# A change to a kernel

A Trainium2 kernel in raw Bass. Each change is traced through the code before it is run; then its result is given, and at the end why.

## The inputs

From the reference program:

~~~python
D_MODEL = 1024
BATCH = 1
SEQ = 256
DEPTH = 1
LRU_WIDTH = 1024
LRU_HEADS = 16
LRU_HEAD_DIM = LRU_WIDTH // LRU_HEADS
LRU_CONV = 4
LRU_C = 8.0
HYENA_WIDTH = 1024
HYENA_ORDER = 2
HYENA_CONV = 3
FILTER_EMB = 33
FILTER_BANDS = (FILTER_EMB - 1) // 2
FILTER_HIDDEN = 64
DECAY_FAST = 0.3
DECAY_SLOW = 1.5
DECAY_TARGET = 1e-2
N_BRANCHES = 2
IN_COLS = 2 * LRU_WIDTH + (HYENA_ORDER + 1) * HYENA_WIDTH + N_BRANCHES * D_MODEL
N_EXPERTS = 16
CAPACITY_FACTOR = 2
D_FF_EXPERT = 2 * D_MODEL
EPS = 1e-6
DEPTH_2 = 2
CHUNK = 64
N_MEM = 256
HEAD_DIM = 64
A_HEADS = 6
A_WIDTH = A_HEADS * HEAD_DIM
A_DECAY_LORA = 32
A_ICLR_LORA = 32
A_VRES_LORA = 32
A_GATE_LORA = 64
A_GN_EPS = 64e-5
A_PROJ = 3 * A_WIDTH + A_DECAY_LORA + A_ICLR_LORA + A_GATE_LORA
B_HEADS = 6
B_WIDTH = B_HEADS * HEAD_DIM
B_PREV_CHUNKS = 8
B_BAND = (B_PREV_CHUNKS + 1) * CHUNK
REL_MAX = 256
N_REL = CHUNK - 1 + REL_MAX + 1
C_GROUPS = 4
C_GROUP_DIM = 64
C_WIDTH = C_GROUPS * C_GROUP_DIM
X_HEADS = 4
def setup_inputs(seed=0):
    out = dict(first_inputs(seed))
    for name, value in second_inputs(seed + 1).items():
        if name != "x":
            out[name + "_2"] = value
    return out
def setup_inputs(seed=0):
    import zlib
    import numpy as np
    out = dict(_drawn_inputs(seed))
    spreads = {}
    factors = {'g_mix': 3.905,
     'lru_b_r': 8.0,
     'lru_b_i': 8.0,
     'conv_b_b': 8.0,
     'filt_b1': 5.806,
     'filt_b2': 2.816,
     'filt_freq': 8.0,
     'g_ffn': 3.399,
     'g_final': 4.459,
     'a_k_k_2': 8.0,
     'a_gn_b_2': 6.207,
     'b_q_gain_2': 5.756,
     'b_k_gain_2': 5.164,
     'norm_cross_2': 4.269,
     'norm_mem_2': 2.908,
     'x_q_gain_2': 4.378,
     'x_k_gain_2': 4.433}
    for name, (base, spread) in spreads.items():
        noise = np.random.default_rng([zlib.crc32(name.encode()), seed]).standard_normal(out[name].shape)
        drawn = base * np.exp(spread * noise) if base else spread * noise
        out[name] = __import__('jax').numpy.asarray(drawn.astype(out[name].dtype))
    for name, factor in factors.items():
        out[name] = (out[name] * factor).astype(out[name].dtype)
    return out
~~~

## The kernel

This version passes the check below. Parts that the changes do not touch are left out, as marked.

~~~python
import math
from contextlib import ExitStack
import numpy as np
import concourse.bass as bass
from concourse import mybir
F32 = mybir.dt.float32
F32R = mybir.dt.float32r
ALU = mybir.AluOpType
ACT = mybir.ActivationFunctionType
AXX = mybir.AxisListType.X
P = 128
T = 256
TT = T // P
D = 1024
KD = D // P
SLOT = 2048
RING = 4
ERING = 16
# ... lines 19 to 24 left out
FSTEPS = FF // 256
AW = 384
HP = AW // P
# ... lines 28 to 33 stand in the diff
def param_columns():
    cols, at = {}, 0
    sizes = [("g_mix", 8), ("conv_a_w", 32), ("conv_a_b", 8), ("lru_b_r", 16), ("lru_b_i", 16),
# ... lines 37 to 50 left out
    cols, at = {}, 0
# ... lines 52 to 95 left out
    tt = np.linspace(0.0, 1.0, T, dtype=f4)[:, None]
# ... lines 97 to 102 left out
def stream_plan():
    plan = []
    for part, first, count in (("a_x", 0, 4), ("hy_v", 8, 4), ("hy_x1", 12, 4), ("hy_x2", 16, 4),
                               ("a_gate", 4, 4), ("gates", 20, 8)):
        plan += [(part, i, "w_in", first + i) for i in range(count)]
    for part in ("w_a_out", "w_b_out", "w_o"):
        plan += [(part, i, part, i) for i in range(4)]
    moe = len(plan)
    after = []
# ... lines 112 to 126 left out
class Banks:
    def __init__(self, plan, banks, sems):
        self.banks, self.sems, self.reader, self.count, self.at = banks, sems, [], [], {}
        seen = {"act": 0, "dve": 0, None: 0}
        for g, (key, reader) in enumerate(plan):
# ... lines 132 to 136 left out
    def bank(self, key):
        return self.banks[self.at[key] % 4]
    def was_read(self, eng, key):
        g = self.at[key]
        eng.wait_ge(self.sems[self.reader[g]], self.count[g])
    def claim(self, pe, key):
        g = self.at[key]
        assert g == self.next, (key, g, self.next)
        self.next += 1
        if g >= 4 and self.reader[g - 4]:
            pe.wait_ge(self.sems[self.reader[g - 4]], self.count[g - 4])
        return self.banks[g % 4]
def dense_plan():
    plan = []
    for part, count, reader in (("a_x", 4, "dve"), ("hy_v", 4, "dve"), ("hy_x1", 4, "dve"), ("hy_x2", 4, "dve"),
                                ("a_gate", 4, "act"), ("gates", 8, "act"),
                                ("w_a_out", 4, "dve"), ("w_b_out", 4, "dve"), ("w_o", 4, "dve")):
        plan += [((part, i), reader) for i in range(count)]
    plan += [(("moe", i), None) for i in range(4)]
    def ffn(l, which):
        for f in range(FSTEPS):
            plan.append(((which, l, "gate", f), "dve"))
# ... lines 159 to 166 stand in the diff
def small_plan():
    plan = []
    def add(reader, *key):
        plan.append((key, reader))
    add("act", "norm", "g_mix")
    for part in ("v", "x1"):
# ... lines 173 to 197 left out
    for tt in range(TT):
# ... lines 199 to 203 left out
    for l in range(LAYERS):
# ... lines 205 to 224 left out
                add("act", "lora", l, kind, i)
        if l:
# ... lines 227 to 249 stand in the diff
        add("act", "norm", f"norm_cross{l}")
        add("act", "xnorm", l, "q", 0)
# ... lines 252 to 262 left out
def program(nc, A, out):
    ctx = ExitStack()
    with ctx:
# ... lines 266 to 272 left out
        def S(name):
            if name not in sems:
                sems[name] = ctx.enter_context(nc.semaphore(name))
            return sems[name]
        PCOL, npc = param_columns()
        CCOL, ncc = constant_columns()
        par = sb("par", [P, npc])
        con = sb("con", [P, ncc])
        ring = [sb(f"ring{i}", [P, SLOT]) for i in range(RING)]
        x = sb("x", [P, KD, T])
        sq = sb("sq", [P, KD, T])
# ... lines 284 to 292 left out
        scr, halves = shared("scr", SCR, [("halves", [P, 2 * KD * T])])
        ctx.enter_context(nc.sbuf_tensor("scr_rest", [P, SCR - 2 * KD * T], F32))
        psd = [ctx.enter_context(nc.psum_tensor(f"psd{i}", [P, 512], F32)) for i in range(4)]
        psx = [ctx.enter_context(nc.psum_tensor(f"psx{i}", [P, 512], F32)) for i in range(4)]
        def at(kib, *shape, parts=P):
            n = math.prod(shape)
            v = scr[0:parts, int(kib * 256):int(kib * 256) + n]
            assert kib * 256 + n <= SCR
            names = " ".join("abcd"[:len(shape)])
            return v if len(shape) == 1 else v.rearrange(
                f"p ({names}) -> p {names}", **{k: s for k, s in zip("abcd", shape)})
        def pc(name, i=0, lo=0, hi=P):
            return par[lo:hi, PCOL[name] + i:PCOL[name] + i + 1]
        def cst(name, n):
            return con[:, CCOL[name]:CCOL[name] + n]
        ident, ones, bones = cst("ident", P), cst("ones", P), cst("bones", P)
        eps_col = con[:, CCOL["eps"]:CCOL["eps"] + 1]
        gneps_col = con[:, CCOL["gneps"]:CCOL["gneps"] + 1]
        plan, MOE, after = stream_plan()
# ... lines 312 to 328 left out
        DB = Banks(dense_plan(), psd, d_read)
        XB = Banks(small_plan(), psx, x_read)
# ... lines 331 to 335 left out
        def x_ready(eng, *key):
            eng.wait_ge(x_done, XB.at[key] + 1)
            return XB.bank(key)
# ... lines 339 to 359 left out
        def tri(bank, n=P):
            return bank[:, 0:HP * n].rearrange("p (q n) -> p q n", q=HP)
# ... lines 362 to 365 left out
        def x_made(eng, part, l, i):
            if part == "g_final":
                eng.wait_ge(h_ready, 4 * NORMS.index(part) + i + 1)
# ... lines 369 to 372 left out
        def hx_at(kib, *shape):
            n = math.prod(shape)
            names = " ".join("abcd"[:len(shape)])
            return hx[:, int(kib * 256):int(kib * 256) + n].rearrange(
                f"p ({names}) -> p {names}", **{k: s for k, s in zip("abcd", shape)})
# ... lines 378 to 393 left out
        mem_n, kv_w = (x, sq), at(32, SLOT)
# ... lines 395 to 397 left out
        fa_hi, fa_lo = (halves[:, i * 1024:(i + 1) * 1024].rearrange("p (f i t) -> p f i t", f=2, i=2) for i in (2, 3))
        ycat, pb, ts = at(0, 8, T), at(8, NPB, T), at(29, 10, T)
# ... lines 400 to 416 stand in the diff
        probT = at(81, 6, 3, P)
        up, wa, wb = at(45, 2, 16 + T), at(48, 2, 16 + T), at(51, 2, 16 + T)
# ... lines 419 to 431 left out
        def _(pe):
            act_halves = (h_hi, h_lo)
            def done(ins):
                ins.then_inc(x_done, 1)
# ... lines 436 to 446 left out
            def norm(g, first=0, last=4):
                q = NORMS.index(g)
                b = XB.bank(("norm", g)) if first else XB.claim(pe, ("norm", g))
                if g in SUMMED:
                    pe.wait_ge(squares_summed, SUMMED.index(g) + 1)
# ... lines 452 to 455 left out
                for k in range(2 * first, 2 * last):
                    if k % 2 == 0:
                        pe.wait_ge(sq_ready, 4 * q + k // 2 + 1)
                    mm = pe.matmul(b[:, 0:T], ones, squares_of.get(g, sq)[:, k, :], start=(k == 0), stop=(k == KD - 1),
                                   skip_group_check=True)
# ... lines 461 to 468 left out
            def dense(key, rhs=act_halves, g=None, ready=None):
# ... lines 470 to 474 left out
                for m, k in tiles:
                    if g is not None and m == 0 and k % 2 == 0:
                        pe.wait_ge(h_ready, 4 * NORMS.index(g) + k // 2 + 1)
# ... lines 478 to 662 left out
            def expert(pair, e, keys):
# ... lines 664 to 683 left out
                mm.then_inc(S("turned"), 1)
# ... lines 685 to 729 left out
            for l in range(LAYERS):
# ... lines 731 to 806 left out
                if l:
# ... lines 808 to 810 left out
                    done(mm)
                    XB.was_read(pe, ("vdown", l))
                    for i in range(2):
                        b = m2(XB.claim(pe, ("vup", l, i)))
                        for m in range(2 if i == 0 else 1):
                            c = (2 * i + m) * P
# ... lines 817 to 834 stand in the diff
                                w(p)
                            b = XB.claim(pe, (name, l, tt, p))
                            for q in range(HP):
                                for r in rows:
                                    mm = pe.matmul(tri(b, n)[r, q, :], MATS[lhs][p][r, q, :], rhs(p, q)[r, :],
                                                   start=True, stop=True)
                            done(mm)
                    def mat(name):
                        return lambda p, q: MATS[name][p][:, q, :]
                    def pair(name, lhs, rhs, n=64):
                        b = [XB.claim(pe, (name, l, tt, p)) for p in range(2)]
                        for q in range(HP):
                            for i in range(P // n):
                                for p in range(2):
                                    o, part = slice(n * i, n * i + n), slice(tt * P + n * i, tt * P + n * i + n)
                                    mm = pe.matmul(tri(b[p], n)[o, q, :], lhs[rows[p], q, part], rhs[rows[p], q, part],
                                                   start=True, stop=True)
                                    if (q, i) == (HP - 1, P // n - 1):
                                        done(mm)
                    def after(*names):
# ... lines 855 to 929 stand in the diff
                            mm = pe.matmul(b[:, m, :], bones, src[:, 2 * i + m, :], start=True, stop=True)
                        done(mm)
                pe.wait_ge(S("mix_cat"), l + 1)
                for i in range(4):
                    dense((("mix_out", l), i))
# ... lines 935 to 975 left out
        def _(act):
            def read(ins):
                ins.then_inc(x_read["act"], 1)
            def copy(o, i):
                return act.activation(o, i, ACT.Copy)
            def cut_weights(j, n):
                act.wait_ge(land[n % RING], 16 * (j // RING + 1))
                words = KD * P if n in half_slot else SLOT
                for half in range(2):
                    c = slice(half * words // 2, (half + 1) * words // 2)
                    act.activation(w_hi[j % 2][:, c], ring[n % RING][:, c], ACT.Copy).then_inc(hi_cut, 1)
            cutter = Cutter(act, cut_weights)
            pieces = [0]
            def cut_act(src, hi, ready=None):
# ... lines 990 to 994 left out
                copy(hi, src).then_inc(S("act_hi_cut"), 1)
# ... lines 996 to 1002 left out
            def norm(g, part=None, l=None, src=None, hi=h_hi, each=None, between=None, before_cut=None, mid=None):
                q = NORMS.index(g)
                src = x if src is None else src
# ... lines 1006 to 1022 left out
            def scaled_hi(g, i, hi):
# ... lines 1024 to 1027 left out
                ins.then_inc(S("act_hi_cut"), 1)
# ... lines 1029 to 1054 left out
            act.activation(tiny[:, 16:32], tiny[:, 0:16], ACT.Exp, scale=-1.0).then_inc(S("lam_exp"), 1)
# ... lines 1056 to 1102 left out
            for i in range(2):
                cut_ahead(cutter, ("w_a_out", 2 * i))
                act.wait_ge(S("filt_red"), i + 1)
                act.activation(sq[0:64, 1 + i, :], sq[0:64, 1 + i, :], ACT.Sin).then_inc(S("filt_sin"), 1)
# ... lines 1107 to 1133 left out
            def expert(pair, e, keys):
# ... lines 1135 to 1137 left out
                    act.wait_ge(S("turned"), 2 * pair + e + 1)
                    copy(actT[:, :, :], psd[0][:, :].rearrange("p (b n) -> p b n", b=4)).then_inc(S("actT"), 1)
# ... lines 1140 to 1143 left out
                    copy(kv_st, psd[0][:, :]).then_inc(S("kv_read"), 1)
                    act.wait_ge(slots_done, PAIR * pair + first + ESLOTS)
                    copy(ye[:, 0, :], psd[2][:, :]).then_inc(S("ye_ready"), 1)
                    if keys:
                        act.wait_ge(S("k_summed"), 2 * pair + e + 1)
                        act.activation(k_rs, psd[1][:, 0:T], ACT.Sqrt, bias=eps_col,
                                       scale=1.0 / 256).then_inc(S("k_root"), 1)
# ... lines 1151 to 1160 left out
            for l in range(LAYERS):
# ... lines 1162 to 1170 left out
                for i in range(11):
# ... lines 1172 to 1176 left out
                    if i == 8:
                        b = x_ready(act, "qk_norm", l, 0)
                        read(act.activation(rq, b[:, 0:12], ACT.Sqrt, bias=eps_col, scale=1.0 / 64))
                        for n in range(2):
                            b = m2(x_ready(act, "qk_norm", l, 1 + n))
                            read(act.activation(rs3[:, 2 * n:2 + n, :], b[:, 0:2 - n, :], ACT.Sqrt, bias=eps_col,
                                                scale=1.0 / 64))
# ... lines 1184 to 1200 left out
                for m in range(2):
                    ins = act.activation(ycat[:, 6 + m, :], b[:, m, :], ACT.Copy, scale=pc(f"c_pool_scale{l}", m))
                read(ins)
                act.wait_ge(S("kk_raw"), l + 1)
                act.activation(sq[:, 0:3, :], kk, ACT.Square).then_inc(S("kk_sq"), 1)
# ... lines 1206 to 1210 left out
                for kind, (dst, bias) in enumerate(((rt, "a_w0"), (aa, "a_a0"), (gg, None))):
                    for i in range(2):
                        b = m2(x_ready(act, "lora", l, kind, i))
                        for m in range(2 if i == 0 else 1):
                            j = 2 * i + m
                            ins = copy(dst[:, j, :], b[:, m, :]) if bias is None else act.activation(
                                dst[:, j, :], b[:, m, :], ACT.Sigmoid, bias=pc(f"{bias}{l}", j))
                        read(ins)
                if l:
                    b = x_ready(act, "vdown", l)
                    read(copy(vtmp, b[0:32, 0:T]))
                    for i in range(2):
                        b = m2(x_ready(act, "vup", l, i))
                        for m in range(2 if i == 0 else 1):
                            j = 2 * i + m
                            ins = act.activation(yy[:, j, :], b[:, m, :], ACT.Sigmoid, bias=pc("a_v0", j))
                        read(ins)
                act.wait_ge(S("decays"), l + 1)
                rate = math.exp(-0.5)
# ... lines 1230 to 1245 stand in the diff
                            b = x_ready(act, name, l, tt, p)
                            if name == "BV":
                                ab_p = ab[:, :, :].rearrange("p (q h) n -> p q h n", h=2)
# ... lines 1249 to 1254 stand in the diff
                for i in range(2):
                    b, m = m2(x_ready(act, "var", l, i)), 2 - i
                    read(act.activation(al[:, 2 * i:2 * i + m, :], b[:, 0:m, :], ACT.Sqrt, bias=gneps_col,
                                        scale=1.0 / 64))
                cut_acts(ycat, h_hi, (0, 1))
                cut_ahead(cutter, (("mix_out", l), 0))
# ... lines 1261 to 1284 left out
        def _(dve):
            def read(ins):
                ins.then_inc(x_read["dve"], 1)
            def dread(ins):
                ins.then_inc(d_read["dve"], 1)
            def tt_(o, a, b, op):
                return dve.tensor_tensor(o, a, b, op)
# ... lines 1292 to 1304 left out
            def low(src, hi, lo, i, flag):
                two = slice(2 * i, 2 * i + 2)
                cut_act(src[:, two, :], hi[:, two, :], lo[:, two, :]).then_inc(S(flag), 1)
            def cut_acts(src, flag=None, pieces_=range(4)):
# ... lines 1309 to 1312 left out
                if flag:
                    dve.drain().then_inc(S(flag), 1)
            def norm(g, dst=None, src=None, halves_=(h_hi, h_lo), before_cut=None, mid=None):
                src = x if src is None else src
# ... lines 1317 to 1319 left out
                dst = h if dst is None else dst
                if before_cut:
                    before_cut()
                for i in range(5):
                    if i < 4:
                        for k in (2 * i, 2 * i + 1):
                            ins = dve.scalar_tensor_tensor(out=dst[:, k, :], in0=src[:, k, :], scalar=pc(g, k),
                                                           in1=rstd[:, :], op0=ALU.mult, op1=ALU.mult)
                        ins.then_inc(S("act_made") if halves_ else h_ready, 1)
                    if i and halves_:
                        two = slice(2 * i - 2, 2 * i)
                        cut_act(dst[:, two, :], *(v[:, two, :] for v in halves_)).then_inc(h_ready, 1)
                if mid:
                    mid()
            def scaled_low(g, i, hi, lo):
# ... lines 1335 to 1339 left out
                ins.then_inc(h_ready, 1)
# ... lines 1341 to 1546 left out
            for i in range(4):
# ... lines 1548 to 1552 left out
                tt_(gated[:, two, :], gated[:, two, :], sq[:, two, :], ALU.add).then_inc(S("act_made"), 1)
# ... lines 1554 to 1631 left out
            for l in range(LAYERS):
# ... lines 1633 to 1717 left out
                dve.scalar_tensor_tensor(out=al[:, :, :], in0=kk, scalar=-1.0, in1=e3, op0=ALU.mult,
                                         op1=ALU.mult).then_inc(S("rw_scaled"), 1)
                dve.drain()
                dve.wait_ge(S("decay_exp"), 3 * l + 3)
# ... lines 1722 to 1788 stand in the diff
                    read(dve.scalar_tensor_tensor(out=yv, in0=b[:, 0:m, :], scalar=-1.0 / 64, in1=yv,
                                                  op0=ALU.mult, op1=ALU.add))
                dve.drain().then_inc(S("y_mean"), 1)
                for j in range(HP):
                    dve.scalar_tensor_tensor(out=e1[:, j, :], in0=r_[:, j, :], scalar=pc(f"a_r_k{l}", j),
# ... lines 1794 to 1860 left out
        def _(pool):
            def load(dst, src, flag):
                pool.dma_start(dst, src).then_inc(S(flag), 16)
# ... lines 1864 to 1907 left out
            for l in range(LAYERS):
# ... lines 1909 to 1921 left out
                src, start = up, 0
                for step, dst in ((1, wa), (2, wb), (4, wa), (8, wb)):
# ... lines 1924 to 1927 left out
                    r = slice(64 * half, 64 * half + 64)
                    inv_n = con[r, CCOL["invcnt"] + tile * T:CCOL["invcnt"] + (tile + 1) * T]
                    pool.tensor_tensor(sq[r, 6 + tile, :], dst[r, tile, 16:16 + T], inv_n, ALU.mult)
                    pool.drain()
                    src = dst
# ... lines 1933 to 1940 stand in the diff
                    XB.was_read(pool, ("vup", l, 1))
                    pool.tensor_tensor(vf, vf, v_, ALU.subtract)
                    pool.drain()
                    pool.tensor_tensor(vf, vf, yy, ALU.mult)
                    pool.drain()
                    pool.tensor_tensor(v_, v_, vf, ALU.add)
# ... lines 1947 to 1953 stand in the diff
                for i in range(4):
                    load(xv[:, :, i * 256:(i + 1) * 256], kv[l, 4 + i].rearrange("p (t c) -> p t c", t=TT),
# ... lines 1956 to 1959 left out
        def _(sp):
            def slot(n, src, words=SLOT):
                if n >= RING:
                    sp.wait_ge(lo_cut, 2 * (n - RING + 1))
                sp.dma_start(ring[n % RING][:, 0:words], src).then_inc(land[n % RING], 16)
            sp.dma_start(x[:, :, :], A["xT"].rearrange("(k p) t -> p k t", p=P)).then_inc(S("x_in"), 16)
            sp.dma_start(con[:, :], A["consts"]).then_inc(S("con_in"), 16)
            sp.dma_start(par[:, :], A["params"]).then_inc(S("par_in"), 16)
            for n, (_, _, name, i) in enumerate(plan):
                slot(n, A[name][i])
            def expert_slot(s, pair):
                e8, t = 16 * pair + 8 * (s // ESLOTS), s % ESLOTS
                dst = e_ring[s % ERING]
                if t < 16:
                    src = A["w_gate" if t < 8 else "w_up"][bass.ds(e8 + t % 8, 1), :, :]
                    src = src.rearrange("a p c -> (a p) c")
                else:
                    src = A["w_down"][bass.ds(e8 + t - 16, 1), :, :, :].rearrange("a i p c -> p (a i) c")
                    dst = dst.rearrange("p (i c) -> p i c", i=2)
                sp.dma_start(dst, src).then_inc(e_land[s % ERING], 16)
# ... lines 1980 to 1991 left out
            def kv_slot(l, j):
                sp.dma_start(kv_w, A["x_wkv"][l, bass.ds(j, 1), :, :].rearrange("a p c -> (a p) c")).then_inc(
# ... lines 1994 to 2011 left out
            for m, (_, _, name, (l, i)) in enumerate(after):
# ... lines 2013 to 2017 left out
                src, words = A[name][l, i], SLOT
                dst = ring[n % RING][:, :]
                if name.endswith("_wo") and name.startswith("ffn"):
                    src = src.rearrange("i p c -> p i c")
                    dst = dst.rearrange("p (i c) -> p i c", i=2)
                elif name == "mix_in" and i == 10:
                    src, dst = src[:, 0:KD * P], dst[:, 0:KD * P]
                sp.dma_start(dst, src).then_inc(land[n % RING], 16)
# ... lines 2026 to 2076 left out
        "mix_out": np.stack([tiles(w) for w in a["w_out_2"]]),
# ... lines 2078 to 2084 left out
    for which in ("ffn1", "ffn2"):
# ... lines 2086 to 2089 left out
    A, arrays = {}, {}
    for name, v in feed.items():
        arrays[f"in_{name}"] = np.ascontiguousarray(v)
        A[name] = nc.dram_tensor(f"in_{name}", v.shape, F32, kind="ExternalInput").ap()
# ... lines 2094 to 2097 left out
~~~

## The check

Each version is built for the chip and then run in the instruction-level simulator with its race detector on. The run must end, and the outputs must be finite and agree with the reference within bounds. A version can fail by a data race, a semaphore race, a deadlock, NaN or inf, wrong values, a read of memory that it has not written, or a refusal by the build. The simulator fills memory that was never written with NaN and refuses most reads of bytes that still belong to an earlier tile.

## Change 1, to the kernel above

~~~diff
--- before.py
+++ after.py
@@ -28,6 +28,7 @@
 NPB = 21
 CH = 32
 SUB = 16
+STATES = T // CH - 1
 GN_EPS = 64e-5
 L2 = 1.5 * 2.0 ** 23
 TWO_PI_HI, TWO_PI_LO = 6.28125, 2 * math.pi - 6.28125
@@ -159,8 +160,8 @@
             plan.append(((which, l, "up", f), "dve"))
     for l in range(LAYERS):
         ffn(l, "ffn1")
-        for part, count, reader in (("mix_in", 11, "dve"), ("mix_out", 4, "dve"), ("x_q", 4, "dve"),
-                                    ("x_o", 4, "dve")):
+        for part, count, reader in (("mix_in", 11, "dve"), ("state", STATES, "dve"), ("mix_out", 4, "dve"),
+                                    ("x_q", 4, "dve"), ("x_o", 4, "dve")):
             plan += [(((part, l), i), reader) for i in range(count)]
         ffn(l, "ffn2")
     return plan
@@ -227,23 +228,24 @@
             add("act", "vdown", l)
             for i in range(2):
                 add("act", "vup", l, i)
+        def turned(tt, names):
+            for x in names:
+                add("dve" if x == "b" else "act", "rw_tr", l, tt, x)
+        turned(0, "abkv")
         for tt in range(TT):
-            for x in "abkv":
-                add("dve" if x == "b" else "act", "rw_tr", l, tt, x)
-            for x, r in (("A", "dve"), ("AT", "dve"), ("BT", "dve"), ("CT", "dve"), ("DT", "dve"),
-                         ("P2", "act"), ("P2T", "act"), ("Q2", "dve"), ("P4", "act"), ("P4T", "act"), ("Q4", "dve"),
-                         ("P8", "act"), ("Q8", "dve"), ("TR", "act"), ("X1", "act"), ("Q32", "dve"),
-                         ("BV", "act"), ("WU", "act")):
+            for x, r in (("A", "dve"), ("AT", "dve"), ("P2", "act"), ("P2T", "act"), ("BT", "dve"), ("Q2", "dve"),
+                         ("P4", "act"), ("P4T", "act"), ("CT", "dve"), ("Q4", "dve"), ("P8", "act"), ("DT", "dve"),
+                         ("Q8", "dve"), ("TR", "act"), ("X1", "act"), ("BV", "act"), ("Q32", "dve"), ("WU", "act")):
                 for p in range(2):
                     add(r, x, l, tt, p)
-            for q in range(HP):
-                add("dve", "M", l, tt, q)
-                add("dve", "N", l, tt, q)
-                add("dve", "RY", l, tt, q)
-            for c in range(4):
-                add("dve", "S", l, tt, c)
-            for p in range(2):
-                add("dve", "y", l, tt, p)
+            if tt == 0:
+                turned(1, "a")
+            for c in range(4 - tt):
+                add("dve", "M", l, tt, c)
+            add("dve", "R", l, tt)
+            if tt == 0:
+                turned(1, "bkv")
+            add("act", "Y", l, tt)
         for x, r in (("mean", "dve"), ("var", "act"), ("bonus", "dve")):
             for i in range(2):
                 add(r, x, l, i)
@@ -400,17 +402,16 @@
         al, rt, be, kt = at(39, HP, T), at(42, HP, T), at(45, HP, T), at(48, HP, T)
         rs3 = al
         rq = tiny[:, 52:64]
-        v_tm, ab, bm, km = hx_at(8, TT, AW), hx_at(11, 6, P), at(51, HP, 4, P), at(57, HP, 4, P)
+        v_tm, ab, bm, km = hx_at(8, TT, AW), hx_at(11, 6, P), at(51, HP, P), at(57, HP, P)
         MATS = {n: [at(63 + 1.5 * (2 * i + p), HP, P) for p in range(2)] for i, n in enumerate(
             ("CT", "DT", "WU"))}
         MATS.update({n: [at(72 + 0.75 * (2 * i + p), HP, 64) for p in range(2)] for i, n in enumerate(
             ("A", "AT", "Aoff", "BT", "Q", "P2", "P2T", "P4", "P4T"))})
         e1, e2, e3, kk, aa, gg, yy = (pb[:, 0:3, :], pb[:, 3:6, :], pb[:, 6:9, :], pb[:, 9:12, :],
                                       pb[:, 12:15, :], pb[:, 15:18, :], pb[:, 18:21, :])
-        MT, y0T, RT = hx_at(0, 4, HP, P), hx_at(6, HP, P), hx_at(14, HP, P)
+        MT, RT = hx_at(0, 4, HP, 64), hx_at(14, HP, P)
         sqf = sq[:, :, :].rearrange("p a t -> p (a t)")
-        Np = sqf[:, 0:768].rearrange("p (c q n) -> p c q n", c=4, q=HP)
-        Xs = sqf[:, 768:768 + 960].rearrange("p (c q n) -> p c q n", c=5, q=HP)
+        Xs = sqf[:, 704:704 + STATES * 192].rearrange("p (c q n) -> p c q n", c=STATES, q=HP)
         lora_up = at(91, AW)
         lo = ts[:, 9, :]
         rbias, prob = at(63, 6, 384), at(72, 6, 384)
@@ -817,18 +818,36 @@
                             mm = pe.matmul(b[:, m, :], vup[:, c:c + P], vtmp, start=True, stop=True)
                         done(mm)
                 rows = [slice(64 * p, 64 * p + 64) for p in range(2)]
+                def turned(tt, names):
+                    for x_ in names:
+                        src = {"a": al, "b": be, "k": kt, "v": ts[:, 6:9, :]}[x_]
+                        if tt == 0 and x_ == "v":
+                            pe.wait_ge(S("v_made"), l + 1)
+                        elif tt == 0:
+                            pe.wait_ge(S("rw_scaled"), 4 * l + "abk".index(x_) + 1)
+                        b = XB.claim(pe, ("rw_tr", l, tt, x_))
+                        for q in range(HP):
+                            mm = pe.transpose(tri(b)[:, q, :], src[:, q, tt * P:(tt + 1) * P], ident)
+                        done(mm)
+                def state_step(g):
+                    DB.was_read(pe, (("state", l), g - 1))
+                    b = tri(DB.bank((("state", l), g)), 64)
+                    for q in range(HP):
+                        for p in range(2):
+                            mm = pe.matmul(b[rows[p], q, :], MT[rows[p], g % 4, q, :], Xs[rows[p], g - 1, q, :],
+                                           start=False, stop=(q == HP - 1), skip_group_check=True)
+                    mm.then_inc(S("state_sum"), 1)
+                def from_state(b, g):
+                    DB.was_read(pe, (("state", l), g - 1))
+                    c = g % 4
+                    for q in range(HP):
+                        for p in range(2):
+                            mm = pe.matmul(tri(b)[rows[p], q, c * CH:(c + 1) * CH], Xs[rows[p], g - 1, q, :],
+                                           RT[rows[p], q, c * CH:(c + 1) * CH], start=False, stop=(c == 3),
+                                           skip_group_check=True)
+                    return mm
+                turned(0, "abkv")
                 for tt in range(TT):
-                    tok = slice(tt * P, (tt + 1) * P)
-                    for xk_, src in (("a", al), ("b", be), ("k", kt), ("v", ts[:, 6:9, :])):
-                        if tt == 0:
-                            if xk_ == "v":
-                                pe.wait_ge(S("v_made"), l + 1)
-                            else:
-                                pe.wait_ge(S("rw_scaled"), 4 * l + "abk".index(xk_) + 1)
-                        b = XB.claim(pe, ("rw_tr", l, tt, xk_))
-                        for q in range(HP):
-                            mm = pe.transpose(tri(b)[:, q, :], src[:, q, tok], ident)
-                        done(mm)
                     def mats(name, lhs, rhs, n=64, wait=()):
                         for p in range(2):
                             for w in wait:
@@ -855,75 +874,103 @@
                         return [lambda p, x=x_: XB.was_read(pe, (x, l, tt, p)) for x_ in names]
                     pair("A", al, be)
                     pair("AT", be, al)
-                    pair("BT", kt, al)
-                    pe.wait_ge(S("rw_scaled"), 4 * l + 4)
-                    pair("CT", be, rt, P)
-                    pair("DT", kt, rt, P)
                     mats("P2", "AT", mat("A"), wait=after("A", "AT"))
                     mats("P2T", "A", mat("AT"))
-                    mats("Q2", "P2", mat("Q"), wait=after("P2"))
+                    pair("BT", kt, al)
+                    mats("Q2", "P2", mat("Q"),
+                         wait=after("P2") + [lambda p: pe.wait_ge(S("q_begun"), 4 * l + 2 * tt + p + 1)])
                     mats("P4", "P2T", mat("P2"), wait=after("P2T"))
                     mats("P4T", "P2", mat("P2T"))
+                    if tt == 0:
+                        pe.wait_ge(S("rw_scaled"), 4 * l + 4)
+                    pair("CT", be, rt, P)
                     mats("Q4", "P4", mat("Q"), wait=after("P4", "Q2"))
                     mats("P8", "P4T", mat("P4"), wait=after("P4T"))
+                    pair("DT", kt, rt, P)
                     mats("Q8", "P2", mat("Q"), wait=after("P8", "Q4"))
                     mats("TR", "Q", lambda p, q: cst("ident64", 64), wait=after("Q8"))
                     mats("X1", "Aoff", mat("Q"))
+                    XB.was_read(pe, ("rw_tr", l, tt, "v"))
+                    mats("BV", "BT", lambda p, q: v_tm[:, tt, (2 * q + p) * 64:(2 * q + p) * 64 + 64],
+                         wait=after("BT"))
                     mats("Q32", "P2T", mat("P4"), wait=after("TR", "X1"))
-                    XB.was_read(pe, ("rw_tr", l, tt, "v"))
-                    mats("BV", "BT", lambda p, q: v_tm[:, tt, (2 * q + p) * 64:(2 * q + p) * 64 + 64])
                     mats("WU", "Q", lambda p, q: ab[:, 2 * q + p, :], n=P, wait=after("Q32", "BV"))
+                    if tt == 0:
+                        turned(1, "a")
+                    wu = MATS["WU"]
+                    vh = [[v_tm[:, tt, (2 * q + p) * 64:(2 * q + p) * 64 + 64] for p in range(2)] for q in range(HP)]
+                    chunk = [slice(CH * c, CH * c + CH) for c in range(4)]
                     for w in after("WU"):
                         w(0)
                         w(1)
                     XB.was_read(pe, ("rw_tr", l, tt, "b"))
+                    b = [XB.claim(pe, ("M", l, tt, c)) for c in range(4 - tt)]
+                    for q in range(HP):
+                        for p in range(2):
+                            for c in range(4 - tt):
+                                mm = pe.matmul(tri(b[c], 64)[rows[p], q, :], wu[p][chunk[c], q, 0:64],
+                                               bm[chunk[c], q, rows[p]], start=True, stop=True)
+                                if (q, p) == (HP - 1, 1):
+                                    done(mm)
                     XB.was_read(pe, ("rw_tr", l, tt, "k"))
+                    b = [tri(DB.claim(pe, (("state", l), 4 * tt + c)), 64) for c in range(4 - tt)]
                     for q in range(HP):
-                        wu = [MATS["WU"][p][:, q, :] for p in range(2)]
-                        b = XB.claim(pe, ("M", l, tt, q))
                         for p in range(2):
-                            mm = pe.matmul(b[rows[p], 0:T], wu[p][:, 0:64], bm[:, q, :, rows[p]],
+                            for c in range(4 - tt):
+                                pe.matmul(b[c][rows[p], q, :], bm[chunk[c], q, rows[p]], wu[p][chunk[c], q, 64:128],
+                                          start=(q == 0), stop=False, skip_group_check=True)
+                            for c in range(4 - tt):
+                                mm = pe.matmul(b[c][rows[p], q, :], km[chunk[c], q, rows[p]], vh[q][p][chunk[c], :],
+                                               start=False, stop=(tt + c == 0 and q == HP - 1), skip_group_check=True)
+                                if (tt, c, q, p) == (0, 0, HP - 1, 1):
+                                    mm.then_inc(S("state_sum"), 1)
+                    for w in after("CT"):
+                        w(0)
+                        w(1)
+                    b = tri(XB.claim(pe, ("R", l, tt)))
+                    for q in range(HP):
+                        for p in range(2):
+                            mm = pe.matmul(b[rows[p], q, :], wu[p][:, q, 0:64], MATS["CT"][p][:, q, :],
                                            start=True, stop=True)
+                    done(mm)
+                    def from_chunks():
+                        for w in after("DT"):
+                            w(0)
+                            w(1)
+                        b = XB.claim(pe, ("Y", l, tt))
+                        for q in range(HP):
+                            for p in range(2):
+                                pe.matmul(tri(b)[rows[p], q, :], wu[p][:, q, 64:128], MATS["CT"][p][:, q, :],
+                                          start=(q == 0), stop=False, skip_group_check=True)
+                            for p in range(2):
+                                pe.matmul(tri(b)[rows[p], q, :], vh[q][p], MATS["DT"][p][:, q, :], start=False,
+                                          stop=False, skip_group_check=True)
+                        return b
+                    for c in range(4 - tt):
+                        XB.was_read(pe, ("M", l, tt, c))
+                    if tt == 0:
+                        for g, name in ((1, "b"), (2, "k"), (3, "v")):
+                            turned(1, name)
+                            state_step(g)
+                        b = from_chunks()
+                        XB.was_read(pe, ("R", l, 0))
+                        for g in (1, 2, 3):
+                            mm = from_state(b, g)
                         done(mm)
-                        b = XB.claim(pe, ("N", l, tt, q))
-                        vh = [v_tm[:, tt, (2 * q + p) * 64:(2 * q + p) * 64 + 64] for p in range(2)]
-                        for c in range(4):
-                            o = [b[rows[p], c * 64:c * 64 + 64] for p in range(2)]
-                            for p in range(2):
-                                pe.matmul(o[p], bm[:, q, c, rows[p]], wu[p][:, 64:128], start=True, stop=False)
-                            for p in range(2):
-                                mm = pe.matmul(o[p], km[:, q, c, rows[p]], vh[p], start=False, stop=True)
-                        done(mm)
-                        b = XB.claim(pe, ("RY", l, tt, q))
-                        for p in range(2):
-                            pe.matmul(b[rows[p], 0:P], wu[p][:, 0:64], MATS["CT"][p][:, q, :], start=True, stop=True)
-                        for p in range(2):
-                            pe.matmul(b[rows[p], P:T], wu[p][:, 64:128], MATS["CT"][p][:, q, :],
-                                      start=True, stop=False)
-                        for p in range(2):
-                            mm = pe.matmul(b[rows[p], P:T], vh[p], MATS["DT"][p][:, q, :], start=False, stop=True)
-                        done(mm)
-                    for c in range(4):
-                        if c == 0:
-                            pe.wait_ge(S("state0"), 2 * l + tt + 1)
-                            XB.was_read(pe, ("RY", l, tt, HP - 1))
-                        else:
-                            XB.was_read(pe, ("S", l, tt, c - 1))
-                        b = XB.claim(pe, ("S", l, tt, c))
-                        for q in range(HP):
-                            mm = pe.matmul(tri(b, 64)[:, q, :], MT[:, c, q, :], Xs[:, c, q, :], start=True, stop=True)
-                        done(mm)
-                    b = [XB.claim(pe, ("y", l, tt, p)) for p in range(2)]
-                    for q in range(HP):
-                        for c in range(4):
-                            for p in range(2):
-                                mm = pe.matmul(tri(b[p])[rows[p], q, c * CH:(c + 1) * CH], Xs[rows[p], c, q, :],
-                                               RT[rows[p], q, c * CH:(c + 1) * CH], start=True, stop=True)
-                                if (q, c) == (HP - 1, 3):
-                                    done(mm)
-                for name, src, flag in (("mean", yy, "y_ready"), ("var", sq[:, 0:3, :], "yc_sq"),
+                    else:
+                        state_step(4)
+                        b = from_chunks()
+                        XB.was_read(pe, ("R", l, 1))
+                        from_state(b, 4)
+                        for g in (5, 6):
+                            state_step(g)
+                            from_state(b, g)
+                        done(from_state(b, 7))
+                XB.was_read(pe, ("Y", l, 1))
+                for name, src, flag in (("mean", yy, None), ("var", sq[:, 0:3, :], "yc_sq"),
                                         ("bonus", e1, "rk_ready")):
-                    pe.wait_ge(S(flag), l + 1)
+                    if flag:
+                        pe.wait_ge(S(flag), l + 1)
                     for i in range(2):
                         b = m2(XB.claim(pe, (name, l, i)))
                         for m in range(2 if i == 0 else 1):
@@ -1230,16 +1277,20 @@
                 act.activation(e3, be[:, :, :], ACT.Exp, scale=-rate).then_inc(S("decay_exp"), 1)
                 act.activation(e2, kt[:, :, :], ACT.Exp, scale=rate).then_inc(S("decay_exp"), 1)
                 act.activation(e1, kt[:, :, :], ACT.Exp, scale=-rate).then_inc(S("decay_exp"), 1)
+                def turned(tt, x_):
+                    b = x_ready(act, "rw_tr", l, tt, x_)
+                    if x_ == "a":
+                        read(copy(ab[:, :, 0:64], tri(b).rearrange("p q (h n) -> p (q h) n", h=2)))
+                    elif x_ == "k":
+                        read(copy(km[:, :, :], tri(b)))
+                    else:
+                        read(copy(v_tm[:, tt, :], b[:, 0:AW]))
+                def from_chunks(tt):
+                    b = x_ready(act, "Y", l, tt)
+                    read(copy(yy[:, :, tt * P:(tt + 1) * P], tri(b)))
+                for x_ in "akv":
+                    turned(0, x_)
                 for tt in range(TT):
-                    b = tri(x_ready(act, "rw_tr", l, tt, "a"))
-                    read(copy(ab[:, :, 0:64], b.rearrange("p q (h n) -> p (q h) n", h=2)))
-                    b = tri(x_ready(act, "rw_tr", l, tt, "k"))
-                    for c in range(4):
-                        ins = act.activation(km[:, :, c, :], b, ACT.Copy,
-                                             scale=con[:, CCOL["chunk"] + c:CCOL["chunk"] + c + 1])
-                    read(ins)
-                    b = x_ready(act, "rw_tr", l, tt, "v")
-                    read(copy(v_tm[:, tt, :], b[:, 0:AW]))
                     for name, dst in (("P2", "P2"), ("P2T", "P2T"), ("P4", "P4"), ("P4T", "P4T"), ("P8", "P2"),
                                       ("TR", "P2T"), ("X1", "P4"), ("BV", None), ("WU", "WU")):
                         for p in range(2):
@@ -1249,6 +1300,10 @@
                                 read(copy(ab_p[:, :, p, 64:128], tri(b, 64)))
                             else:
                                 read(copy(MATS[dst][p][:, :, :], tri(b, P if name == "WU" else 64)))
+                    if tt == 0:
+                        for x_ in "akv":
+                            turned(1, x_)
+                    from_chunks(tt)
                 act.wait_ge(S("y_mean"), l + 1)
                 act.activation(sq[:, 0:3, :], yy, ACT.Square).then_inc(S("yc_sq"), 1)
                 cut_acts(ycat, h_hi, (2, 3))
@@ -1722,67 +1777,49 @@
                 for dst, a_, b_ in ((be, aa, e2), (kt, k_, e2), (rt, r_, e1)):
                     tt_(dst[:, :, :], a_, b_, ALU.mult).then_inc(S("rw_scaled"), 1)
                 rows = [slice(64 * p, 64 * p + 64) for p in range(2)]
+                def mask(name, n=64):
+                    return cst(name, n).unsqueeze(1).broadcast_to([P, HP, n])
+                def masked(tt, name, n=64):
+                    for p in range(2):
+                        b = tri(x_ready(dve, name, l, tt, p), n)
+                        for dst, mk in {"A": (("Aoff", "off32"), ("A", "low16")), "AT": (("AT", "up16"),),
+                                        "BT": (("BT", "up32"),), "CT": (("CT", "upi32"),),
+                                        "DT": (("DT", "upi32"),)}[name]:
+                            ins = tt_(MATS[dst][p], b, mask(mk, n), ALU.mult)
+                        read(ins)
+                def add_to_q(tt, name):
+                    dve.drain()
+                    for p in range(2):
+                        b = tri(x_ready(dve, name, l, tt, p), 64)
+                        read(tt_(MATS["Q"][p], b, MATS["Q"][p], ALU.add))
+                def state(g):
+                    dve.wait_ge(S("state_sum"), STATES * l + g + 1)
+                    b = tri(DB.bank((("state", l), g)), 64)
+                    end = (g + 1) * CH - 1
+                    dread(tt_(Xs[:, g, :, :], b, e1[:, :, end:end + 1].broadcast_to([P, HP, 64]), ALU.mult))
                 for tt in range(TT):
                     tok = slice(tt * P, (tt + 1) * P)
                     b = tri(x_ready(dve, "rw_tr", l, tt, "b"))
-                    for c in range(4):
-                        ins = dve.tensor_scalar(bm[:, :, c, :], b, con[:, CCOL["chunk"] + c:CCOL["chunk"] + c + 1],
-                                                None, ALU.mult)
-                    read(ins)
-                    def mask(name, n=64):
-                        return cst(name, n).unsqueeze(1).broadcast_to([P, HP, n])
-                    for name, kinds in (("A", (("Aoff", "off32"), ("A", "low16"))), ("AT", (("AT", "up16"),)),
-                                        ("BT", (("BT", "up32"),)), ("CT", (("CT", "upi32"),)),
-                                        ("DT", (("DT", "upi32"),))):
-                        for p in range(2):
-                            n = P if name in ("CT", "DT") else 64
-                            b = tri(x_ready(dve, name, l, tt, p), n)
-                            if name == "BT" and p == 0:
-                                dve.drain()
-                                for pp in range(2):
-                                    tt_(MATS["Q"][pp], MATS["AT"][pp], mask("ident64"), ALU.add)
-                            for dst, mk in kinds:
-                                ins = tt_(MATS[dst][p], b, mask(mk, n), ALU.mult)
-                            read(ins)
-                    for name in ("Q2", "Q4", "Q8", "Q32"):
-                        dve.drain()
-                        for p in range(2):
-                            b = tri(x_ready(dve, name, l, tt, p), 64)
-                            read(tt_(MATS["Q"][p], b, MATS["Q"][p], ALU.add))
-                    if tt == 0:
-                        dve.wait_ge(S("mt_zero"), l + 1)
-                    for q in range(HP):
-                        b = x_ready(dve, "M", l, tt, q)
-                        for p in range(2):
-                            ins = tt_(MT[rows[p], :, q, rows[p]],
-                                      b[rows[p], 0:T].rearrange("p (c n) -> p c n", c=4),
-                                      ident[rows[p], rows[p]].unsqueeze(1).broadcast_to([64, 4, 64]), ALU.add)
-                        read(ins)
-                        ends = e1[:, q, tt * P + CH - 1:(tt + 1) * P:CH]
-                        b = x_ready(dve, "N", l, tt, q)
-                        read(tt_(Np[:, :, q, :], b[:, 0:T].rearrange("p (c n) -> p c n", c=4),
-                                 ends.unsqueeze(2).broadcast_to([P, 4, 64]), ALU.mult))
-                        b = x_ready(dve, "RY", l, tt, q)
-                        tt_(RT[:, q, :], b[:, 0:P], rt[:, q, tok], ALU.add)
-                        read(dve.tensor_copy(y0T[:, q, :], b[:, P:T]))
-                    if tt == 0:
-                        dve.memset(Xs[:, 0, :, :], 0.0)
-                    else:
-                        dve.tensor_copy(Xs[:, 0, :, :], Xs[:, 4, :, :])
-                    dve.drain().then_inc(S("state0"), 1)
-                    for c in range(4):
-                        b = tri(x_ready(dve, "S", l, tt, c), 64)
-                        for q in range(HP):
-                            end = tt * P + (c + 1) * CH - 1
-                            ins = dve.scalar_tensor_tensor(out=Xs[:, c + 1, q, :], in0=b[:, q, :],
-                                                           scalar=e1[:, q, end:end + 1], in1=Np[:, c, q, :],
-                                                           op0=ALU.mult, op1=ALU.add)
-                        read(ins)
+                    read(dve.tensor_copy(bm[:, :, :], b))
+                    masked(tt, "A")
+                    masked(tt, "AT")
+                    dve.drain()
                     for p in range(2):
-                        b = tri(x_ready(dve, "y", l, tt, p))
-                        read(tt_(yy[rows[p], :, tok], b[rows[p], :, :], y0T[rows[p], :, :], ALU.add))
-                    dve.drain()
-                dve.drain().then_inc(S("y_ready"), 1)
+                        tt_(MATS["Q"][p], MATS["AT"][p], mask("ident64"), ALU.add).then_inc(S("q_begun"), 1)
+                    masked(tt, "BT")
+                    add_to_q(tt, "Q2")
+                    masked(tt, "CT", P)
+                    add_to_q(tt, "Q4")
+                    masked(tt, "DT", P)
+                    add_to_q(tt, "Q8")
+                    add_to_q(tt, "Q32")
+                    for c in range(4 - tt):
+                        b = tri(x_ready(dve, "M", l, tt, c), 64)
+                        read(tt_(MT[:, c, :, :], b, mask("ident64"), ALU.add))
+                    b = tri(x_ready(dve, "R", l, tt))
+                    read(tt_(RT[:, :, :], b, rt[:, :, tok], ALU.add))
+                    for g in range(4 * tt, min(4 * tt + 4, STATES)):
+                        state(g)
                 for i in range(2):
                     b, m = m2(x_ready(dve, "mean", l, i)), 2 - i
                     yv = yy[:, 2 * i:2 * i + m, :]
@@ -1933,8 +1970,6 @@
                 pool.drain()
                 pool.tensor_tensor(up[:, :, 16:16 + T], sq[:, 6:8, :], up[:, :, 16:16 + T], ALU.subtract)
                 pool.drain().then_inc(S("pooled"), 1)
-                pool.memset(MT, 0.0)
-                pool.drain().then_inc(S("mt_zero"), 1)
                 v_, vf = ts[:, 6:9, :], v_first[:, :, :]
                 pool.wait_ge(S("kk_raw"), l + 1)
                 if l:
@@ -1947,7 +1982,7 @@
                 else:
                     pool.tensor_copy(vf, v_)
                 pool.drain().then_inc(S("v_made"), 1)
-                XB.was_read(pool, ("RY", l, 1, HP - 1))
+                pool.wait_ge(S("state_sum"), STATES * (l + 1))
                 pool.wait_ge(S("kv_stage_free"), 16 + 16 * EXPERTS)
                 load(xk[:, :, :].rearrange("p (i m) t -> p i (m t)", m=2), kv[l, 0:4].rearrange("i p c -> p i c"),
                      f"kv_in{l}")
~~~

### Trace

1. Hunks in order.
- `STATES = T // CH - 1` = 256/32 − 1 = 7.
- `dense_plan` gains 7 `state` entries per layer (psd banks, reader dve) between `mix_in` and `mix_out`.
- `small_plan` is reordered; M is per chunk, R and Y are new, N/RY/S/y go.
- Buffers: `bm`, `km` lose the chunk dimension; `MT` becomes [P,4,3,64]; `Np`, `y0T` go; `Xs` moves to words 704..2048 of `sq`.
- PE: `turned`, `state_step`, `from_state`, `from_chunks`; semaphores `q_begun`, `state_sum`.
- Act: copies for a/k/v and Y into `yy`.
- DVE: `masked`, `add_to_q`, `state`; `state0`, `y_ready` go.
- Pool: the `MT` memset and `mt_zero` go; the `xk` load waits on `state_sum`.

2. Does the PE claim order match the plan (`assert g == self.next`)? The plan has A, AT, P2, P2T, BT, Q2, P4, P4T, CT, Q4, P8, DT, Q8, TR, X1, BV, Q32, WU; the PE calls run in that order. Then at tt=0: a(1), M0..M3, R, b, k, v, Y. PE: `turned(1, "a")`, four M claims, R, three `turned` calls, then the claim inside `from_chunks()`. At tt=1: M0..M2, R, Y. They match. `done` fires in claim order too: M's `done` comes at (q,p)=(2,1) for c=0,1,2,3.

3. Do reader orders match? Act reads P2, P2T, P4, P4T, P8, TR, X1, BV, WU, then a, k, v of tile 1, then Y. DVE reads b, A, AT, BT, Q2, CT, Q4, DT, Q8, Q32, M, R. Both follow the plan filtered by reader, so the counts hold.

4. Can the tile boundary deadlock? Number WU=0,1, a=2, M=3..6, R=7, b=8, k=9, v=10, Y=11, A(1)=12,13, AT(1)=14,15. M3 waits for a's read, which act makes after WU. R waits for M0, b for M1, Y for R. DVE, after R, enters `state(0)`, needing `state_sum` 1; PE gave that at km (c=0,q=2,p=1), before R. PE's `state_step(1)` waits for that read, sends 2, and so on to `state(3)`. Only then does DVE read b(1), and A(1) at 12 waits for it after PE has finished Y. Act meanwhile needs k(9), behind `state_step(1)`, which needs only DVE. No cycle.

5. Middle of a tile: Q2 waits P2T reads, P2 and `q_begun` 4l+2tt+p+1. DVE adds 2 per tile before `masked(tt, "BT")`, and P4's bank needs BT's read, which precedes Q2 on DVE. P8's bank needs CT's read, between Q2 and Q4 on DVE. DT's bank needs Q4, Q8's needs P8. Each points backwards.

6. `state_sum`: one from N at g=0 and one each from `state_step` 1..6, so 7 a layer. DVE waits 7l+g+1; only PE increments. At tt=1 claims 4,5,6 take the banks of 0,1,2, already read. `state_step(4)` uses `MT[..., 0]` of tile 1 after its M read; `from_state(b, 7)` waits for state 6. The last trip closes.

7. PSUM accumulation: in N, q=0 starts, q=1,2 do not. Does p=1's start destroy p=0's sum? The Trainium skill's PSUM page confines a start to the bank and the 32-partition quadrants written; p=0 is quadrants 0,1 and p=1 is 2,3. For q=1 the columns have clear bits after q=0, so bm overwrites and km adds; `state_step` then adds. Y is alike: `start=(q == 0)` for both p, then DT, then state terms on columns c·32..c·32+31. Nothing restarts the bank before DVE or act reads it.

8. Row tiles: `wu[p][chunk[c], ...]` starts at 0, 32, 64, 96, as does `bm[chunk[c], ...]`, so both operands share a row group. Four row groups may overlap; each c has its own bank, and bm and km of one c use one group. `state_step` and `from_state` put groups 0 and 64 in one bank, but in output quadrants 0-1 and 2-3. The skill's PSUM page reports the row-tile error for one bank × quadrant, though it quotes a guide stated per bank. The retained `mats` loop over `r in rows` has this same diagonal shape, and it ran under this simulator. R and `from_chunks` use all 128 rows.

9. `Xs`: 704 + 7·192 = 2048, the end of `sq`. Word 704 lies in `sq[:,2,:]`. The first square, `kk_sq`, precedes scaling; the second waits `y_mean`, after Y, hence after all `Xs` reads. Pool uses `sq[:,6:8]` (1536..2048), shared by `Xs[4]`..`Xs[6]`; Pool drains `pooled` before `v_made`, PE waits `v_made` before v, and states come later. Other `sq` users are left out.

10. `MT` without the memset: `tt_(MT[:, c, :, :], b, mask("ident64"), ALU.add)` writes all partitions and the 64 columns that `state_step` reads; M filled both halves of `b`. At tt=1 it is overwritten only after PE has issued and completed tile 0's state steps, since `x_done` for tile 1's M comes after them on PE, and that skill page has matmuls complete in program order.

11. Overwrites by the early transposes: `ab` is rewritten after WU(0), `km` and `bm` after N(0), by the same `x_done` argument; `v_tm[:, 1]` is separate from `v_tm[:, 0]`, which `from_chunks()` still reads. `RT` of tile 1 is written after R(1), behind Y(0). Same-engine chains on Q keep `dve.drain()` between AT, Q and each add.

12. Arithmetic: formerly x_new = e·S + e·N; now e·(N + MᵀX), with `end = (g + 1) * CH - 1`. `e1` is read before DVE reuses it for the bonus. Chunk 0 has zero state, so tile 0 takes g=1,2,3 only. Slicing 32 partitions equals the old chunk scaling. `tt_` has one PSUM input each time.

13. `yy` is written by act after Y; Pool's use of `yy` precedes `v_made`. PE waits `XB.was_read(pe, ("Y", l, 1))` before mean, replacing `y_ready`; DVE changes `yy` only after mean.

14. Pool's `xk` load: 7(l+1) is reached at `state_step(6)`, after `from_chunks()`. Only RT and Xs remain to be read, and the old wait also left RT and Xs in use. The new wait is later for bm, km, v_tm and MATS.

15. Dense completion counting is left out: if it counted `DB.at` positions directly, seven silent entries would stall `mix_out`. The printed lines do not show it; the `moe` entries are planned with reader `None`, and their printed users signal by named semaphores.

16. No printed line fails. The riskiest new access is the shared Y/state bank with non-starting accumulations across both partition halves, closed by `start=(q == 0)` per half and the quadrant-wide clearing. The leftover doubt is the hidden dense counter. The forecast is a pass.

Verdict before the run: it passes the check (chance of passing: 80 in 100).

### Result

The version passed the check. It also gave the right result on a Trainium2 chip.

## Why change 1 passed

A near version failed with a data race:

~~~text
RaceCondition: Single-core race (core 0)
READ(scr) without proper synchronization with prior op WRITE(scr) which is DVE instruction #832, but this READ is only synchronized with DVE instructions through #831.
Prior Instruction I-18410 : DVE TensorTensor out=[dt.float32@scr_set+19968:[[24576, 128], [1, 192]]] in=[dt.float32@scr_set+18816:[[24576, 128], [1, 192]], dt.float32@con_set+640:[[1640, 128], [0, 3], [1, 64]]] op=AluOpType.add 
[cut]
~~~

From that version to this one:

~~~diff
--- before.py
+++ after.py
@@ -878,5 +878,6 @@
                     mats("P2T", "A", mat("AT"))
                     pair("BT", kt, al)
-                    mats("Q2", "P2", mat("Q"), wait=after("P2"))
+                    mats("Q2", "P2", mat("Q"),
+                         wait=after("P2") + [lambda p: pe.wait_ge(S("q_begun"), 4 * l + 2 * tt + p + 1)])
                     mats("P4", "P2T", mat("P2"), wait=after("P2T"))
                     mats("P4T", "P2", mat("P2T"))
@@ -1805,5 +1806,5 @@
                     dve.drain()
                     for p in range(2):
-                        tt_(MATS["Q"][p], MATS["AT"][p], mask("ident64"), ALU.add)
+                        tt_(MATS["Q"][p], MATS["AT"][p], mask("ident64"), ALU.add).then_inc(S("q_begun"), 1)
                     masked(tt, "BT")
                     add_to_q(tt, "Q2")
~~~

The easiest place to break is the first read of `MATS["Q"]`. The change moves `pair("BT", kt, al)` behind P2 and P2T, and Q2 follows at once.

In the old order Q was protected indirectly. DVE formed Q before its BT reads, and DT, four banks after BT, could be claimed only after those reads, well before Q2. Now Q2's bank is that of P2T, and `after("P2")` adds P2; act reads both. The claims up to Q2 reach no further on DVE than the AT reads, which precede the Q write. P4's claim needs BT's read, but P4 comes after Q2.

The line that keeps it right is `pe.wait_ge(S("q_begun"), 4 * l + 2 * tt + p + 1)`, paired with `.then_inc(S("q_begun"), 1)` on each add. Two adds per tile and two tiles give four per layer, so each p waits for its own write.

The near version lacks exactly this pair. Its message names a DVE add, #832, unsynchronised past #831, writing scr word 19968 = 78 × 256, `MATS["Q"][0]`, from word 18816 = 73.5 × 256, `MATS["AT"][0]`. The reader is cut; likely it is PE's Q2 matmul for p = 0. The rule, that a cross-engine read must wait for its write, is the message's.

The trace in hindsight. Step 5 decided it most nearly: it lists the P2T, P2 and `q_begun` waits correctly, but as a check on cycles, not as the only order between DVE's write of Q and PE's read. Step 16 ranked the "shared Y/state bank" as riskiest instead, which the near run does not support; Y and the states do not share a bank, since Y is claimed from `psx` and the states from `psd`, and what each bank shares is its two partition halves.

Step 12, "`tt_` has one PSUM input each time", is false: the add that forms Q takes `MATS["AT"][p]` and a mask, so none. Step 14, "Only RT and Xs remain to be read", is false: `state(6)` still reads `e1`.

Step 15 rested on left-out dense counting; the pass settles that no stall occurs there. The pass and the chip result also settle the accumulation doubts of steps 7 and 8 for this kernel.

To carry over. When a reordering moves a matmul forward, recount which engine's reads its bank claim and the explicit waits up to it really cover, and check that one of them follows the other engine's write of each operand that this matmul is to read, not only an earlier write of it.
